# A change to a kernel

A Trainium2 kernel in Tile. Each change is traced through the code before it is run; then its result is given, and at the end why.

## The inputs

From the reference program:

~~~python
D_MODEL = 1024
BATCH = 1
SEQ = 512
DEPTH = 4
DEC_BATCH = 1
DEC_SEQ = 64
PAST_LEN = 512
CHUNK = 64
N_MIXERS = 3
N_HEADS = 16
N_KV_HEADS = 4
HEAD_DIM = 64
GQA_GROUP = N_HEADS // N_KV_HEADS
WINDOW = 128
WIN_CHUNKS = WINDOW // CHUNK
NUM_BUCKETS = 32
MAX_DISTANCE = 128
CONV_WIDTH = 31
MIX_BLOCK = 128
CMLP_GROUPS = 4
CMLP_DIM = 2 * D_MODEL
D_FF = 2816
FFN_CONV_WIDTH = 3
N_ATTN_LAYERS = (DEPTH + 2) // 3
N_CONV_LAYERS = (DEPTH + 1) // 3
N_CMLP_LAYERS = DEPTH // 3
RMS_EPS = 1e-6
LN_EPS = 1e-5
kernel_name = 'hybrid_chunk_causal_streaming_encoder_step'
~~~

The reference program's inputs, by name, type and shape:

~~~text
x_prompt: float32 [1, 512, 1024]
x_sample: float32 [1, 64, 1024]
cache_attn_k: float32 [2, 1, 128, 4, 64]
cache_attn_v: float32 [2, 1, 128, 4, 64]
state_conv: float32 [1, 1, 30, 1024]
state_ffn_conv: float32 [4, 1, 2, 5632]
rel_bias_table: float32 [32, 16]
norm_gain: float32 [4, 4, 1024]
attn_w_qkv: float32 [2, 1024, 1536]
attn_b_qkv: float32 [2, 1536]
attn_w_o: float32 [2, 1024, 1024]
attn_b_o: float32 [2, 1024]
attn_sinks: float32 [2, 16]
conv_w_pw1: float32 [1, 1024, 2048]
conv_b_pw1: float32 [1, 2048]
conv_w_dw: float32 [1, 31, 1024]
conv_b_dw: float32 [1, 1024]
conv_ln_g: float32 [1, 1024]
conv_ln_b: float32 [1, 1024]
conv_w_pw2: float32 [1, 1024, 1024]
conv_b_pw2: float32 [1, 1024]
cmlp_w_in: float32 [1, 1024, 4096]
cmlp_b_in: float32 [1, 4096]
cmlp_ln_g: float32 [1, 2048]
cmlp_ln_b: float32 [1, 2048]
cmlp_w_s: float32 [1, 4, 128, 128]
cmlp_b_s: float32 [1, 4, 128]
cmlp_w_out: float32 [1, 2048, 1024]
cmlp_b_out: float32 [1, 1024]
ffn_w_up: float32 [4, 1024, 5632]
ffn_w_dw: float32 [4, 3, 5632]
ffn_b_dw: float32 [4, 5632]
ffn_w_down: float32 [4, 2816, 1024]
~~~

## The kernel

This version passes the check below. Parts that the changes do not touch are left out, as marked.

~~~python
from contextlib import ExitStack
import concourse.bass as bass
import concourse.tile as tile
from concourse import mybir
from concourse.masks import make_identity
from concourse._compat import with_exitstack
F32 = mybir.dt.float32
F32R = mybir.dt.float32r
I32 = mybir.dt.int32
AF = mybir.ActivationFunctionType
ALU = mybir.AluOpType
AX = mybir.AxisListType
PSUM = bass.MemoryType.PSUM
DRAM = bass.MemoryType.DRAM
P = 128
D = 1024
KD = 8
NT = 576
HALF = ((0, 256), (256, 320))
FF = 2816
NF = 22
NEG = -1.0e30
APART = 1
CPACKS = (5, 4, 4, 4, 4, 4, 3, 3)
CORDER = (
    "R0 H2 R08 y0 R1 y1 R2 t1 H2 t0 i1 h2 g1 y2 r1 i0 l2 b1 C1 l2 g0 h2 d1 r0 d1 b0 x2 v0 l2 v1 l2 d0 x2 d03 C0 d0 x2 d04 "
    "x2 d0 t2 d1 i2 g2 d1 e1 H3 t2 e1 d1 i2 g2 e1 d1 b2 H3 d1 e0 d1 h3 d1 e0 d12 e0 d1 h3 e0 d12 e0 l32 e1 C2 j0 l3 x3 j1 "
    "l3 d2 x3 d24 x3 t3 H4 d2 i3 d22 x3 d2 H4 d22 h4 d2 e2 l42 e2 d2 H5 h4 d2 e2 l42 e2 g3 H5 y5 t3 r2 h5 x4 j2 v2 l5 i3 l5 "
    "g3 H6 h5 x4 y3 y7 b3 l52 C3 r3 t4 x4 v3 d3 i4 g4 d33 x4 h6 d34 x5 H6 t4 d3 i4 g4 x5 d3 b4 C4 d32 h6 d3 e3 t5 d3 e3 i5 "
# ... lines 30 to 36 stand in the diff
    "m002 n00 i01 l10 S01 e00 S01 l10 x02 e00 m01 e00 m01 e00 t02 m01 f00 i02 m01 h11 n01 r00 a00 S02 g00 a00 e01 t02 S02 "
    "g00 x03 e01 m022 i02 l11 e01 m02 h12 m02 T00 n02 t03 S03 e01 l11 S03 f01 x03 m03 i03 m03 P00 r01 e02 m03 g01 m03 e02 "
    "n03 g01 e02 l12 e03 l12 V00 e03 x10 a012 o002 t03 e03 w00 i03 w00 e03 T01 t10 x10 f03 P01 r03 a03 i10 g03 a03 e02 g03 "
    "f02 h13 r02 a02 g02 a02 T03 l13 g02 T01 P03 t10 S04 P01 T03 l13 S05 i10 V01 m04 m05 P03 m05 T02 o01 m04 o01 S05 n04 "
    "T02 P02 w01 S06 w01 e04 m05 S06 P02 m05 x11 n05 e04 m062 f04 e05 r04 B02 e05 m062 e05 g04 V02 n06 e05 t11 f05 a04 e06 "
    "V03 r05 a05 o02 g05 a05 o02 T04 e06 x11 g05 w022 o032 P04 w03 e06 w03 e06 f06 O00 r06 T05 a06 g06 T04 a06 S07 P05 t11 "
    "g06 S07 P04 m07 S08 i11 T06 m07 i11 V04 m08 P06 V05 m07 T06 m07 o04 o05 S08 n07 o05 m08 o04 x12 P06 w052 e07 m08 e07 "
    "m08 n08 e07 w042 e07 V06 z00 f07 t12 e08 S09 r07 x12 a07 o06 g07 o06 m09 i12 w06 g07 e08 w06 m09 e08 n09 a07 e08 z00 "
    "f08 T07 e09 t12 x13 e09 r08 a08 f09 g08 i12 a08 B03 r09 P07 a09 O01 g08 T07 t13 g09 S102 P07 z01 T08 i13 T09 m10 V07 "
# ... lines 46 to 56 left out
BORDER = {
    "xf": (
# ... lines 59 to 61 left out
        "P0 j0 P2 r0 P0 r0 Z0 j05 P3 j0 P2 j0 P3 r02 J0 r05 P3 v0 R0 x0 Z3 q0 v1 s0 v2 P1 h0 x1 Z2 v3 s1 P1 n0 h1 Z1 x2 n1 "
        "U3 h2 U0 e0 s2 U3 x3 U0 U2 n2 s3 U1 v4 h3 U0 x4 U1 n3 U2 s4 v5 U1 h4 U0 v6 U2 n4 g0 v7 x5 U2 x6 U0 s5 U2 x7 h5 U3 "
        "e1 s6 U1 s7 U3 n5 h6 g0 h7 n6 U3 n7 o0 U1 U3 O0 U1 k02 U0 k02 U1 k02 U0 k02 U1 k0 K0 U0 M0 U2 U3 f0 U2 U3 U2 f1"
    ),
    "vf": (
# ... lines 67 to 69 left out
        "x0 P2 v1 s0 P1 P2 x1 h0 Z2 v2 q0 x2 h1 P1 Z1 n0 s1 n1 s2 U1 h2 e0 U2 U1 n2 U2 v3 U0 x3 U1 U0 v4 s3 U2 v5 h3 g0 x4 "
        "n3 h4 U0 x5 U3 s4 U1 n4 h5 U0 v6 s5 U1 x6 U0 v7 h6 U2 x7 U3 s6 n5 U2 s7 U3 n6 h7 U1 e1 g0 n7 U1 o0 U2 U1 O0 U0 k02 "
        "U3 k02 U0 k02 U3 k02 U0 k0 K0 U3 M0 U2 U3 f0 U2 U3 f1"
    ),
    "fv": (
# ... lines 75 to 77 left out
        "j0 B0 j02 P0 j0 P2 j0 P3 j02 P2 j0 P3 j0 P2 r0 J0 r06 Z3 r02 v0 x0 R0 v1 s0 P0 x1 Z0 q0 v2 h0 Z1 x2 s1 n0 h1 Z2 v3 "
        "h2 n1 s2 U3 e0 U0 U3 U0 x3 U2 e1 U1 s3 U2 h3 U1 n2 g0 n3 U0 v4 U3 x4 U0 v5 U3 s4 x5 U2 h4 U1 v6 s5 U2 n4 h5 U1 x6 "
        "U3 n5 s6 U0 v7 h6 U2 x7 U0 U3 n6 h7 U2 s7 U0 n7 U3 U0 U3 U1 g0 U1 o0 U2 U1 O0 U2 U1"
    ),
    "fm": (
# ... lines 83 to 85 left out
        "P3 j0 P0 j0 Z0 r02 j03 P3 j0 P2 j0 P3 j0 P2 r02 J0 r05 Z2 v0 x0 R0 v1 s0 x1 P1 h0 P3 Z3 v2 q0 x2 s1 P1 n0 h1 Z1 v3 "
        "h2 n1 U0 s2 U4 e0 U0 U4 x3 U1 U3 e1 s3 U1 U3 h3 g0 n2 n3 U1 v4 U4 U1 x4 U0 v5 s4 U4 x5 U0 h4 U5 v6 h5 U2 n4 U5 s5 "
        "U2 n5 U4 v7 U0 U1 x6 U0 x7 s6 U2 U1 h6 U2 h7 U5 n6 U2 s7 n7 U5 U1 g0 U1 o0 U5 U0 O0 U0 k0 U5 k02 U2 k02 U5 k02 U2 "
        "k0 U3 k0 K0 U3 M0 U2 U3 f0 U5 U3 U4 U3 U4 U3 U4 f1"
    ),
    "fa": (
# ... lines 92 to 94 left out
        "P0 j0 Z2 j05 B0 j02 P0 j0 Z0 r05 J0 r04 R0 v0 x0 P3 q0 P1 v1 P3 h0 P1 x1 Z1 s0 n0 h1 P3 v2 Z3 s1 n1 e0 U3 U1 x2 U0 "
        "U1 e1 s2 U0 h2 U4 v3 U2 n2 U4 U2 x3 U1 v4 s3 U0 x4 h3 U4 g0 v5 h4 n3 s4 U2 n4 U3 U0 x5 U2 v6 h5 U0 x6 U2 s5 n5 U1 "
        "s6 U4 v7 h6 U0 x7 U1 n6 U4 s7 U1 h7 g0 n7 U1 o0 U0 U1 O0 U0 k02 U2 k0 U3 k02 U2 k02 U3 k02 U2 K0 U3 M0 U4 U3 f0 U4 "
# ... lines 98 to 131 left out
):
    nc = tc.nc
    V, S, G, T = nc.vector, nc.scalar, nc.gpsimd, nc.tensor
# ... lines 135 to 142 left out
    sp = pool("small", 2)
# ... lines 144 to 149 left out
    def mm_tile(name):
        return mmp.tile([P, 512], F32, tag="mm", name=name)
    def ms_tile(name):
        return msp.tile([P, 512], F32, tag="ms", name=name)
    def h_tile(name, dt=F32R):
        return hp.tile([P, NT], dt, tag="h", name=name)
    def b_tile(name, shape, dt=F32):
        return bp.tile(shape, dt, tag="b", name=name)
    def u_tile(name, shape, dt=F32):
        return up.tile(shape, dt, tag="ub", name=name)
# ... lines 160 to 163 left out
    ident = cp.tile([P, P], F32, tag="ident", name="ident")
    make_identity(nc, ident)
    ident4 = cp.tile([P, 32], F32, tag="ident4", name="ident4")
    by_four = ident.rearrange("p (m s) -> p m s", s=4)
    G.tensor_tensor(ident4, by_four[:, :, 0], by_four[:, :, 1], ALU.add)
    for q in (2, 3):
        G.tensor_tensor(ident4, ident4, by_four[:, :, q], ALU.add)
    ones = cp.tile([P, P], F32, tag="ones", name="ones")
    G.memset(ones, 1.0)
    thirty2 = cp.tile([P, 1], F32, tag="thirty2", name="thirty2")
    G.memset(thirty2, 1.0 / 32)
    def columns(name, pieces, n, tile_pool=None, tag="ct", bufs=2):
        pt = ms_tile(f"{name}_ps")
        ct = (tile_pool or sp).tile([P, n], F32, tag=tag, bufs=bufs, name=name)
        at, group, used, stage = 0, [], 0, None
# ... lines 179 to 189 left out
        for a in starts:
# ... lines 191 to 199 left out
            T.transpose(pt[:, a : a + m], stage[:m], ident[:m, :m])
        S.copy(ct, pt[:, :n])
# ... lines 202 to 205 left out
    def staged(name, load, shape):
# ... lines 207 to 210 left out
        names = " ".join("abc"[: len(shape)])
# ... lines 212 to 217 left out
    def split_weights(stage, eng=V):
# ... lines 219 to 221 left out
        for a in range(0, n, WCUT):
            e = min(n, a + WCUT)
            S.copy(hi[:, a:e], st[:, a:e])
# ... lines 225 to 240 left out
    def mm3(ps, items, start=0, stop=None):
        n = len(items)
        for i in range(start, n if stop is None else stop):
# ... lines 244 to 247 left out
    def bank(name, m=P, n=512):
        made = []
        def get():
            if not made:
                made.append(mm_tile(name)[:m, :n])
            return made[0]
        return get
    class Product:
        def __init__(self, bank, items, w=0):
# ... lines 257 to 268 left out
    def finish(parts):
        for part in parts:
            if part:
                for product in part[0]:
                    product.all()
                part[1]()
    def rsqrt_steps(name, ps, n, scale, eps):
        def narrow(tag, dt=F32):
            return sp.tile([P, 5], dt, tag=f"rq_{tag}", name=f"{name}_{tag}")[:, :n]
        v, b = narrow("v"), narrow("b", I32)
        y = b.bitcast(F32)
        t, u, z, w, o, s1, s2 = (narrow(tag) for tag in ("t", "u", "z", "w", "o", "s1", "s2"))
        return o, [
            lambda: V.tensor_scalar(v, ps, scale, eps, ALU.mult, ALU.add),
            lambda: V.tensor_scalar(b, v.bitcast(I32), -0.5, 1597463007.0, ALU.mult, ALU.add),
            lambda: V.tensor_tensor(t, y, y, ALU.mult),
            lambda: V.scalar_tensor_tensor(u, t, -0.5 * 0.375, v, ALU.mult, ALU.mult),
            lambda: V.scalar_tensor_tensor(z, u, 1.5 * 0.375, y, ALU.add, ALU.mult),
            lambda: V.tensor_tensor(s1, z, z, ALU.mult),
            lambda: V.scalar_tensor_tensor(s2, s1, 1.0 / 0.375**2, v, ALU.mult, ALU.mult),
            lambda: V.scalar_tensor_tensor(w, s2, 10.0 / 3.0, s2, ALU.subtract, ALU.mult),
            lambda: V.scalar_tensor_tensor(o, w, 5.0, z, ALU.add, ALU.mult),
# ... lines 291 to 296 left out
    class RowSums:
        def __init__(self, name, hf, ps=None):
            self.ps, self.hf, self.first = ms_tile(f"{name}_c") if ps is None else ps, hf, True
        def add(self, parts, last, weight=None):
            columns = [(0, P, 0, 0), (0, P, 1, P)] + [(0, 64, 2, 256), (64, 64, 2, 192)] * self.hf
            ops = [(t, c) for t in parts for c in columns]
            for q, (t, (o, m, j, a)) in enumerate(ops):
                T.matmul(self.ps[o : o + m, j : j + 1], t[:, a : a + m], (ones if weight is None else weight)[:, :1], start=self.first, stop=(last and q >= len(ops) - 1 - self.hf))
                self.first = False
        def all(self, parts):
            self.add(parts, True)
            return self.ps[:, : 2 + self.hf]
    def spread(name, r, hf, ps=None, upper=False):
        ps = ms_tile(f"{name}_b") if ps is None else ps
        for j in range(2):
            T.matmul(ps[:, j * P : (j + 1) * P], r[:, j : j + 1].to_broadcast([P, P]), ident, start=True, stop=True)
        if hf == 1:
            a = 64 * upper
            T.matmul(ps[:, 256:320], r[a : a + 64, 2:3].to_broadcast([64, P]), ident[a : a + 64, a : a + 64], start=True, stop=True)
        return ps[:, : HALF[hf][1]]
    def half(t, hf):
        a, n = HALF[hf]
        return t[:, a : a + n]
    class Squares:
        def __init__(self, name, acc, hf, apart, new=w_tile):
            self.name, self.acc, self.hf, self.apart, self.new = name, half(acc, hf), hf, apart, new
            self.n, self.parts, self.rows = 0, [self.acc], None
        def add(self, src, eng=None):
            def square(q):
                if eng:
                    eng.tensor_tensor(q, src, src, ALU.mult)
                else:
                    S.activation(q, src, AF.Square)
            if self.n == 0:
                square(self.acc)
            else:
                q = self.new(f"{self.name}_sq{self.n}", [P, 320])[:, : HALF[self.hf][1]]
                square(q)
                if self.n < KD - self.apart:
                    G.tensor_tensor(self.acc, self.acc, q, ALU.add)
                else:
                    self.parts.append(q)
            self.n += 1
        def begin(self):
            self.rows = RowSums(self.name, self.hf)
            self.rows.add(self.parts[:-1], False)
            self.parts = self.parts[-1:]
        def sums(self):
# ... lines 345 to 349 left out
    class BankSums:
        def __init__(self, name, acc, hf, new, tag=ms_tile):
            self.name, self.acc, self.hf, self.new, self.tag = name, half(acc, hf), hf, new, tag
            self.n, self.parts, self.ps = 0, [], None
        def add(self, src):
            q = self.new(f"{self.name}_sq{self.n + len(self.parts)}", [P, 320])[:, : HALF[self.hf][1]]
            S.activation(q, src, AF.Square)
            self.parts.append(q)
        def flush(self):
            if self.ps is None:
                self.ps = self.tag(f"{self.name}_c")
            for q in self.parts:
                g = 32 * (self.n % 4)
                T.matmul(self.ps[g : g + 32, : HALF[self.hf][1]], ones[:, :32], q, start=(self.n < 4), stop=(self.n >= 4))
                self.n += 1
            self.parts = []
        def copy(self):
            S.copy(self.acc, self.ps[:, : HALF[self.hf][1]])
        def sums(self):
            rows = RowSums(self.name, self.hf, self.ps)
            rows.add([self.acc], True, thirty2)
            return self.ps[:, : 2 + self.hf]
    x = [xp.tile([P, NT], F32, tag=f"x{t}", name=f"x{t}") for t in range(KD)]
    class Norm:
        def __init__(self, i, s):
# ... lines 375 to 377 left out
            self.hi = [h_tile(f"{n}_hi{t}") for t in range(KD)]
            self.lo = [h_tile(f"{n}_lo{t}") for t in range(KD)]
            self.acc = cp.tile([P, NT], F32, tag="accx", name=f"{n}_acc")
            self.R = cp.tile([P, NT], F32, tag="R", name=f"{n}_R")
            self.r, self.sq = [None, None], [None, None]
        def high(self, t, hf):
            S.activation(half(self.hi[t], hf), half(x[t], hf), AF.Copy, scale=gain(self.i, self.s, t))
        def low(self, t, hf):
            V.scalar_tensor_tensor(half(self.lo[t], hf), half(x[t], hf), gain(self.i, self.s, t), half(self.hi[t], hf).bitcast(F32), ALU.mult, ALU.subtract)
        def square(self, t, hf, eng=None):
            if self.sq[hf] is None:
                if (self.i, self.s) == (layers[0], 0):
                    self.sq[hf] = Squares(f"{self.name}_{hf}", self.acc, hf, 0)
                else:
                    self.sq[hf] = BankSums(f"{self.name}_{hf}", self.acc, hf, w_tile, ms_tile if hf else mm_tile)
            self.sq[hf].add(half(x[t], hf), *(eng,) * (eng is not None))
        def rms_steps(self, hf):
            self.r[hf], steps = rsqrt_steps(f"{self.name}_{hf}", self.sq[hf].sums(), 2 + hf, 1.0 / D, 1e-6)
            return steps
        keep = False
        def spread(self, hf):
            S.copy(half(self.R, hf), spread(f"{self.name}_{hf}", self.r[hf], hf, self.sq[hf].ps))
# ... lines 400 to 403 left out
        def pair(self, k, hf):
            return half(self.hi[k], hf), half(self.lo[k], hf)
        def products(self, w, hf):
            return [((w[0][:, k], w[1][:, k]), self.pair(k, hf)) for k in range(KD)]
        def tokens(self, k, a, n):
            return self.hi[k][:, a : a + n], self.lo[k][:, a : a + n]
    class Output:
        def __init__(self, i, s, bias=None):
            self.i, self.s, self.bias = i, s, bias
            self.name = f"o{i}_{s}"
            self.y = [h_tile(f"{self.name}_y{m}", F32) for m in range(KD)]
            acc = cp.tile([P, NT], F32, tag="accy", name=f"{self.name}_acc")
            self.final = (i, s) == (layers[-1], 3)
            self.sq = [Squares(f"{self.name}_0", acc, 0, APART, u_tile), Squares(f"{self.name}_1", acc, 1, OPART, u_tile) if self.final else BankSums(f"{self.name}_1", acc, 1, u_tile)]
            self.r, self.left = [None, None], []
        def psum(self, m, hf):
            return mm_tile(f"{self.name}_p{m}_{hf}")[:, : HALF[hf][1]]
        def evacuate(self, m, hf, ps, first, last, square=True):
            ys = half(self.y[m], hf)
            if not first:
                V.tensor_tensor(ys, ps, ys, ALU.add)
            elif self.bias is not None:
                S.activation(ys, ps, AF.Identity, bias=self.bias[:, m : m + 1])
            else:
                S.copy(ys, ps)
            if last and square:
                self.sq[hf].add(ys)
                if self.final:
                    S.activation(ys, ys, AF.Copy, scale=gain(self.i, self.s, m))
        def scale_steps(self, hf):
            self.r[hf], steps = rsqrt_steps(f"{self.name}_{hf}", self.sq[hf].sums(), 2 + hf, 1.0 / D, 1e-6)
            return steps
        def block(self, name, wchunk, per, kt, first, last, tail=4, m0=0):
            for m0 in range(m0, KD, per):
# ... lines 438 to 442 left out
                for hf in range(2):
                    for m in range(m0, m0 + per):
                        if hf and last and m0 >= KD - tail:
                            self.left.append((m, items(m, hf)))
                            continue
# ... lines 448 to 462 left out
    def between(out, n, begun):
        kind = "f" if out.s == 3 else "v" if out.i % 3 == 1 else "x"
# ... lines 465 to 467 left out
        at = {}
        def part(hf, j):
            made = parts[hf]
            while sum(len(p[0]) for p in made) <= j:
                made.append(next(begun[len(made)]))
            return [q for p in made for q in p[0]][j]
        def times(*key):
            k = at[key] = at.get(key, -1) + 1
# ... lines 476 to 481 left out
        def do(kind, t):
            hf = int(kind.islower())
            ys, xs = half(out.y[t], hf), half(x[t], hf)
            if kind == "L":
                evacuations[t] = late[t]()
            elif kind == "E":
                evacuations[t](square=False)
            elif kind == "Q":
                out.sq[1].add(half(out.y[out.left[t][0]], 1))
            elif kind == "G":
                out.sq[1].flush()
            elif kind == "F":
                out.sq[1].copy()
            elif kind in "DI":
                chains["cj"["DI".index(kind)]] = out.scale_steps("DI".index(kind))
            elif kind in "BO":
                chains["rk"["BO".index(kind)]] = n.rms_steps("BO".index(kind))
            elif kind in "cjrk":
                chains[kind].pop(0)()
            elif kind in "dJ":
                hf = "dJ".index(kind)
                rb[hf] = spread(f"{out.name}_{hf}", out.r[hf], hf, out.sq[hf].ps)
            elif kind == "w":
                load(t)
            elif kind == "l":
                lows[t].pop(0)()
            elif kind in "Vv":
                V.tensor_tensor(ys, rb[hf], ys, ALU.mult)
            elif kind in "Xx":
                V.scalar_tensor_tensor(xs, ys, gain(out.i, out.s, t), xs, ALU.mult, ALU.add)
            elif kind in "Hh":
                n.high(t, hf)
            elif kind in "Ss":
                n.square(t, hf)
            elif kind in "Nn":
                n.low(t, hf)
            elif kind in "Ag":
                n.sq[hf].flush()
            elif kind in "ao":
                n.sq["ao".index(kind)].copy()
            elif kind in "RK":
                hf = "RK".index(kind)
                rb[n, hf] = spread(f"{n.name}_{hf}", n.r[hf], hf, n.sq[hf].ps)
            elif kind in "qM":
                hf = "qM".index(kind)
                S.copy(half(n.R, hf), rb[n, hf])
            elif kind == "P":
                part(0, t).early(times("P", t))
            elif kind == "Z":
                part(0, t).late()
            elif kind == "U":
                part(1, t).step(times("U", t))
# ... lines 534 to 541 left out
    def after(out):
        xo = {}
        def turned(name, src, b, c):
            n = 128 if b < 4 else 64
            pt = mm_tile(name)
            for t in range(4):
                T.transpose(pt[:n, t * P : (t + 1) * P], src[c * 4 + t][:, b * P : b * P + n], ident)
            return pt[:n]
        def turn(b, c):
            xo[b, c] = b_tile(f"xo{b}_{c}", [P, 512])[: 128 if b < 4 else 64]
            S.copy(xo[b, c], turned(f"xo{b}_{c}_p", x, b, c))
        def store(b, c, pt):
# ... lines 554 to 557 left out
            if b == 4:
                q = b_tile(f"yo{b}_{c}", [P, 512])[:n]
                S.activation(q, pt, AF.Copy, scale=r)
                G.tensor_tensor(o, q, o, ALU.add)
            else:
                V.scalar_tensor_tensor(o, pt, r, o, ALU.mult, ALU.add)
# ... lines 564 to 604 left out
    def turn_x(pieces, blocks):
        for b in blocks:
            n = 128 if b < 4 else 64
            for c in range(2):
                pt = mm_tile(f"xt{b}_{c}")
                for t in range(4):
                    T.transpose(pt[:, t * P : t * P + n], pieces[b, c][:n, t * P : (t + 1) * P], ident[:n, :n])
                for t in range(4):
                    (V.tensor_copy if t % 2 else S.copy)(x[c * 4 + t][:, b * P : b * P + n], pt[:, t * P : t * P + n])
    FBLK = ((0, 2), (2, 4), (6, 4), (10, 4), (14, 4), (18, 4))
    def ffn(i):
# ... lines 616 to 619 left out
        fo = sp.tile([P, 2, 2, 44], F32, tag="fo", bufs=1, name=f"f{i}_fo")
# ... lines 621 to 623 left out
        def pair(p):
            n = f"f{i}_{p}"
            ws = []
            for q in range(2):
                ws.append(wload(f"{n}_w{q}", w_up, 0, KD, q * FF + p * P, P, lo_eng(p)))
# ... lines 629 to 636 left out
            for hf in range(2):
                ps = [bank(f"{n}_p{hf}{q}", n=HALF[hf][1]) for q in range(2)]
                def evacuate(hf=hf, ps=ps):
                    if hf == 0:
                        begin()
                    for q in range(2):
                        b = 2 + hf * 256
                        V.tensor_tensor(ub[q][:, b : b + 256], ps[q]()[:, :256], h.R[:, hf * 256 : hf * 256 + 256], ALU.mult)
                        if hf == 1:
                            V.tensor_tensor(ub[q][:, 516:580], ps[q]()[:, 256:320], h.R[:, 512:576], ALU.mult)
                yield [Product(ps[q], h.products(ws[q], hf)) for q in range(2)], evacuate
            cv = [None, None]
            for q in range(2):
# ... lines 650 to 654 left out
                V.scalar_tensor_tensor(y, ub[q][:, 1:579], ct[:, 1, c : c + 1], y, ALU.mult, ALU.add)
                V.scalar_tensor_tensor(y, ub[q][:, 0:578], ct[:, 0, c : c + 1], y, ALU.mult, ALU.add)
                cv[q] = y
            S.activation(cv[0], cv[0], AF.Gelu_apprx_tanh)
            am = w_tile(f"{n}_a", [P, NT])
            V.tensor_tensor(am[:, 0:512], cv[0][:, 0:512], cv[1][:, 0:512], ALU.mult)
            V.tensor_tensor(am[:, 512:576], cv[0][:, 514:578], cv[1][:, 514:578], ALU.mult)
            a_hi[p] = b_tile(f"{n}_ah", [P, NT], F32R)
            a_lo[p] = b_tile(f"{n}_al", [P, NT], F32R)
            S.copy(a_hi[p], am)
            V.tensor_tensor(a_lo[p], am, a_hi[p].bitcast(F32), ALU.subtract)
        def block(b):
            k0, nk = FBLK[b]
            last = b == len(FBLK) - 1
            def wchunk(m0):
                return wload(f"f{i}_d{b}_{m0}", w_down, k0, nk, m0 * P, 256)
            def kt(k, hf):
                return half(a_hi[k0 + k], hf), half(a_lo[k0 + k], hf)
# ... lines 673 to 689 left out
        for s, dst in ((0, p_ffn_conv), (1, s_ffn_conv)):
            pt = ms_tile(f"f{i}_fo{s}")
            T.transpose(pt[:88, :P], fo[:, s].rearrange("p t c -> p (t c)"), ident)
            rows = sp.tile([88, P], F32, tag="forow", bufs=1, name=f"f{i}_fr{s}")
            S.copy(rows, pt[:88, :P])
            nc.sync.dma_start(dst[i, 0].rearrange("w (c p) -> (w c) p", p=P), rows)
    rel = []
    def relative_bias():
# ... lines 698 to 701 left out
        oh = b_tile("onehot_sb", [32, LT])
        nc.sync.dma_start(oh, onehot)
        pb = ms_tile("bias_ps")
        T.matmul(pb[:16, :LT], table, oh, start=True, stop=True)
        bsb = b_tile("bias_sb", [16, LT])
# ... lines 707 to 713 left out
    def attention(i, j, late=False):
# ... lines 715 to 719 left out
        ct = sp.tile([P, 18], F32, tag="ct", name=f"{n}_ct")
        vb = sp.tile([P, 256], F32, tag="mix", name=f"{n}_vb")
        sink = sp.tile([P, 2, 16], F32, tag="sink", name=f"{n}_sink")
        nsink = sp.tile([P, 2, 16], F32, tag="nsink", name=f"{n}_nsink")
        vt = [b_tile(f"{n}_v{c}", [P, 2, 256]) for c in range(3)]
        ks = b_tile(f"{n}_ks", [P, 2, 192])
        def constants():
# ... lines 727 to 731 left out
            pt = ms_tile(f"{n}_ctp")
            T.transpose(pt[:, :18], rows, ident[:18, :18])
            S.copy(ct, pt[:, :18])
# ... lines 735 to 743 left out
            ck = b_tile(f"{n}_ck", [P, 256])
            nc.sync.dma_start(ck, cache_attn_k[j, 0].rearrange("w h d -> w (h d)"))
            nc.sync.dma_start(vt[2][:, 1], cache_attn_v[j, 0].rearrange("w h d -> w (h d)"))
            ptc = ms_tile(f"{n}_ckp")
            for p in range(2):
                T.transpose(ptc[:, p * P : (p + 1) * P], ck[:, p * P : (p + 1) * P], ident)
            S.copy(ks[:, :, 0:128], ptc[:, :256].rearrange("p (a b) -> p a b", a=2))
# ... lines 751 to 753 left out
        def project(name, w, hf, bias, prompt, sample):
            ps = bank(name, n=HALF[hf][1])
            def evacuate():
                for dst, a, e in ((prompt, 0, 256), (sample, 256, 320))[: 1 + hf]:
                    V.tensor_tensor(dst, ps()[:, a:e], h.R[:, hf * 256 + a : hf * 256 + e], ALU.mult)
                    S.activation(dst, dst, AF.Identity, bias=bias)
            return Product(ps, h.products(w, hf)), evacuate
        kt = [b_tile(f"{n}_k{p}", [P, 512]) for p in range(2)]
# ... lines 762 to 764 left out
        def value(b):
            m = 128 if b < 4 else 64
            ps = bank(f"{n}_vp{b}", m, 256)
            def evacuate():
                r = h.r[b // 2] if b < 4 else h.r[1]
                c = b % 2 if b < 4 else 2
                V.scalar_tensor_tensor(vtok(b), ps(), r[:m, c : c + 1], vb[:m], ALU.mult, ALU.add)
            return Product(ps, [(h.tokens(k, b * P, m), (wv[k // 4][0][:, k % 4], wv[k // 4][1][:, k % 4])) for k in range(KD)], 1), evacuate
# ... lines 773 to 776 left out
        def keys():
            for p in range(2):
                wk.append(wload(f"{n}_wk{p}", w_qkv, 0, KD, 1024 + p * P, P, V if late else lo_eng(0)))
# ... lines 780 to 793 left out
        pk = ms_tile(f"{n}_kop")
        for p in range(2):
            T.transpose(pk[:, p * P : (p + 1) * P], kt[p][:, 384:512], ident)
            T.transpose(pk[:64, 256 + p * P : 256 + (p + 1) * P], ks[:, p, 128:192], ident)
        S.copy(ko[:, 0], pk[:, :256])
        S.copy(ko[:64, 1], pk[:64, 256:512])
# ... lines 800 to 805 left out
        qt, qs = {}, b_tile(f"{n}_qs", [P, 2, 4, 64])
# ... lines 807 to 812 left out
        def query_weights(p, g):
            def load(st):
                for s in range(2):
                    c = p * 512 + s * 256 + g * 64
                    nc.sync.dma_start(st[:, :, s * 64 : s * 64 + 64], rows_cols(w_qkv, 0, KD, c, 64))
            split((p, g), f"{n}_wq{p}{g}", load, [KD, P])
        def query(p, g):
            hf = len(turns.setdefault((p, g), []))
            ps = mm_tile(f"{n}_qp{p}{g}{hf}")[:, : HALF[hf][1]]
# ... lines 822 to 828 left out
        def query_turn(p, g):
            hf = turned[p, g]
            turned[p, g] += 1
            if hf == 0:
                qt[p, g] = b_tile(f"{n}_q{p}{g}", [P, 512])
            for dst, a, e in parts_of(p, g, hf):
                V.tensor_tensor(dst, turns[p, g][hf][:, a:e], h.R[:, hf * 256 + a : hf * 256 + e], ALU.mult)
# ... lines 836 to 843 left out
        def load_bias(group):
            p, c = divmod(group, 2)
            bt = [b_tile(f"{n}_bt{group}{s}", [P, 2, 256]) for s in range(2)]
# ... lines 847 to 849 left out
            bs = b_tile(f"{n}_bs{group}", [P, 2, 192])
# ... lines 851 to 860 left out
        class Unit:
# ... lines 862 to 870 left out
            def next(self, kind):
                k = self.at.get(kind, 0)
# ... lines 873 to 876 left out
            def narrow(self, tag):
                return sp.tile([P, 4], F32, tag=tag, bufs=3, name=f"{self.name}_{tag}")[:, : self.nh]
# ... lines 879 to 884 left out
            def scores(self):
# ... lines 886 to 891 left out
                for s in range(2):
                    ro = slice(64 * s, 64 * s + 64)
                    ps = mm_tile(f"{self.name}_sp{k}{s}")[:, :nk]
# ... lines 895 to 901 left out
            def maxima(self):
                j, ps, bias = self.left.pop(0)
                V.tensor_tensor_reduce(out=self.sc(j), in0=ps, in1=bias, scale=0.125, scalar=NEG, op0=ALU.add, op1=ALU.max, accum_out=self.mx[:, j : j + 1])
            def shift(self):
                self.nm, self.es = self.narrow("nm"), self.narrow("es")
                V.scalar_tensor_tensor(self.by_s(self.nm), self.by_s(self.mx), -1.0, self.of_sink(nsink), ALU.mult, ALU.min)
                V.tensor_tensor(self.by_s(self.es), self.of_sink(sink), self.by_s(self.nm), ALU.add)
# ... lines 909 to 915 left out
            def reciprocals(self):
                self.ri = self.narrow("ri")
                V.tensor_tensor(self.es, self.es, self.den, ALU.add)
# ... lines 919 to 925 left out
            def turn(self):
# ... lines 927 to 930 left out
                pp = ms_tile(f"{self.name}_tp{k}")
                for j in range(nh):
                    T.transpose(pp[:kn, j * P : (j + 1) * P], self.sc(j)[:, k * P : k * P + kn], ident)
                self.turned.append((pp, kn))
            def keep(self):
# ... lines 936 to 938 left out
                S.copy(pT[:kn, : nh * P], pp[:kn, : nh * P])
                self.pT.append((pT, kn))
            def values(self):
                p, b, w = self.p, self.b, self.nh // 2 * P
                self.po = mm_tile(f"{self.name}_o")
# ... lines 944 to 951 left out
            def columns(self, kind):
                q = self.next(kind)
                w = 64 if self.smp else P
                return (self.p, 2 * self.c + q), self.po[:, q * w : (q + 1) * w], slice(self.b * P, self.b * P + w)
            def high(self):
# ... lines 957 to 959 left out
                S.copy(o_hi[o][:, at], src)
# ... lines 961 to 971 left out
        def output_tile(p):
            return lambda k, hf: (half(o_hi[p, k], hf), half(o_lo[p, k], hf))
# ... lines 974 to 981 left out
        def output_sum(m):
            hf = summed.get(m, 0)
            summed[m] = hf + 1
            V.tensor_scalar(half(out.y[m], hf), first_half[m][hf], out.bias[:, m : m + 1], None, ALU.add)
# ... lines 986 to 990 left out
        def do(kind, at):
# ... lines 992 to 997 left out
            elif kind == "B":
                load_bias(at)
            elif kind == "O":
                split(("o", at), *output_load(0, 2 * at))
            elif kind == "z":
                lows["o", at].pop(0)()
            elif kind == "Y":
                output_product(at)
            elif kind == "y":
# ... lines 1007 to 1024 left out
    def conv_module(i, j):
        n = f"v{i}"
        rows = lambda a, k: (a[j].rearrange("(c p) -> c p", p=P), k)
        packs, at = [], 296
# ... lines 1029 to 1037 left out
        V.tensor_copy(pm.rearrange("p (r s) -> p r s", s=4), ident.rearrange("p (s r) -> p r s", s=4))
        pps = ms_tile(f"{n}_tp_ps")
        T.matmul(pps[:, : at - 296], pm, ct[:, 296:at], start=True, stop=True)
        tp = sp.tile([P, at - 296], F32, tag="tp", bufs=1, name=f"{n}_tp")
        S.copy(tp, pps[:, : at - 296])
        stt = columns(f"{n}_st", [(state_conv[j, 0].rearrange("w (c p) -> (w c) p", p=P), 240)], 240, tag="mix").rearrange("p (w c) -> p w c", c=8)
        gl, po = {}, []
        halves, place = {}, {}
        ngain = sp.tile([P, 8], F32, tag="ngain", bufs=1, name=f"{n}_ngain")
        V.tensor_scalar(ngain, ct[:, 24:32], -1.0, None, ALU.mult)
        ds = {}
        yield
        def weights_in(c, q, eng):
            return wload(f"{n}_{c}_w{q}", conv_w_pw1[j], 0, KD, q * D + c * P, P, eng)
        def begin_gated(c):
            g = gl[c] = b_tile(f"{n}_{c}_glu", [P, 636])
            G.memset(g[:, 0:30], 0.0)
            G.tensor_copy(g[:, 542:572], stt[:, :, c])
        class Gated:
            def __init__(self, c, hf, ws):
                self.c, self.hf, self.m = c, hf, f"{n}_{c}"
                self.ps = [bank(f"{self.m}_p{hf}{q}", n=HALF[hf][1]) for q in range(2)]
                self.products = [Product(self.ps[q], h.products(ws[q], hf)) for q in range(2)]
            def turn(self):
                self.t = []
                for q in range(2):
                    self.t.append(up.tile([P, 320], F32, tag="ub", name=f"{self.m}_t{self.hf}{q}")[:, : HALF[self.hf][1]])
                    V.tensor_tensor(self.t[q], self.ps[q](), half(h.R, self.hf), ALU.mult)
            def sigmoid(self):
                S.activation(self.t[1], self.t[1], AF.Sigmoid, bias=ct[:, 8 + self.c : 9 + self.c])
            def gate(self):
                c, g = self.c, gl[self.c]
                for to, a, e in ((30, 0, 256), (572, 256, 320))[: 1 + self.hf]:
                    to += 256 * self.hf * (a == 0)
                    V.scalar_tensor_tensor(g[:, to : to + e - a], self.t[0][:, a:e], ct[:, c : c + 1], self.t[1][:, a:e], ALU.add, ALU.mult)
# ... lines 1073 to 1076 left out
        def pointwise(c):
# ... lines 1078 to 1082 left out
            for hf in range(2):
                half_ = Gated(c, hf, ws)
                if hf:
                    halves[c] = [None, half_]
                    place.update({(kind, c): 1 for kind in "tig"})
                yield half_.products, half_.all
        cuts = ((0, 256), (256, NB))
        class Tile:
# ... lines 1091 to 1099 left out
            def copies(self):
                w = NB + self.te - 4
                self.cp = [b_tile(f"{self.m}_g{q}", [P, w]) for q in range(4)]
# ... lines 1103 to 1116 left out
            def vector(self):
                k, w, g = self.tap("d")
                if k == self.te:
                    self.cv = b_tile(f"{self.m}_cv", [P, NB])
                    S.activation(self.cv, g, AF.Identity, bias=ct[:, 16 + self.c : 17 + self.c], scale=w)
                else:
                    V.scalar_tensor_tensor(self.cv, g, w, self.cv, ALU.mult, ALU.add)
            def tensor(self):
                k = self.k["e"]
                self.k["e"] += 1
                if k == 0:
                    self.pc = [mm_tile(f"{self.m}_pc{z}") for z in range(2)]
                for z, (a, e) in enumerate(cuts):
                    for q in range(4):
                        T.matmul(
                            self.pc[z][32 * q : 32 * q + 32, : e - a], self.dg[q][:, k], self.cp[q][:, a + 4 * k : e + 4 * k],
                            start=(k == 0), stop=(self.c < 4 and k == self.packs - 1),
                        )
            def tensor_end(self):
                pc = self.pc
# ... lines 1137 to 1146 stand in the diff
                c, g = self.c, self.g
                if c % 2 == 0:
                    po.append(sp.tile([30, 2, 256], F32, tag="mix", name=f"{n}_po{c}"))
                self.pt = pt = ms_tile(f"{self.m}_ro")
                T.transpose(pt[:30, 0:P], g[:, 512:542], ident)
                T.transpose(pt[:30, P : 2 * P], g[:, 606:636], ident)
            def rows(self):
                c, pt = self.c, self.pt
                S.copy(po[c // 2][:, :, (c % 2) * P : (c % 2 + 1) * P], pt[:30, : 2 * P].rearrange("p (a b) -> p a b", a=2))
# ... lines 1156 to 1175 stand in the diff
                for at, d in enumerate(ds.values()):
                    T.matmul(ps[hf], ones, half(d, hf), start=(at == 0), stop=(at == len(ds) - 1))
            yield
            for hf in range(2):
                S.mul(half(about, hf), ps[hf], -1.0 / (len(ds) * P))
            yield
            for d in ds.values():
                V.tensor_tensor(d, d, about, ALU.add)
            yield
        squared = set()
# ... lines 1186 to 1192 left out
        about = b_tile(f"{n}_about", [P, NT])
        sums = []
        tiles, ws, out_ws, lows, steps = {}, {}, {}, {}, []
        def tile_of(c):
            if c not in tiles:
                tiles[c] = Tile(c)
            return tiles[c]
        stages = []
        def load(*args):
            name, w, k0, nk, c0, ncol = args
            stages.append(staged(name, lambda st: nc.sync.dma_start(st, rows_cols(w, k0, nk, c0, ncol)), [nk, ncol]))
        def split(key, weights):
            n0 = len(pending)
            weights.append(split_weights(stages.pop(0), None))
            lows.setdefault(key, []).extend(pending[n0:])
# ... lines 1208 to 1216 stand in the diff
                    steps.append(spread(f"{h.name}_1", h.r[1], 1))
                else:
                    S.copy(half(h.R, 1), steps.pop())
            elif kind in "mnu":
                if kind == "m":
                    steps.append(centre())
                next(steps[0])
            elif kind == "H":
                q = asked[c] = asked.get(c, -1) + 1
                load(f"{n}_{c}_w{q}", conv_w_pw1[j], 0, KD, q * D + c * P, P)
            elif kind == "h":
                split(c, ws.setdefault(c, []))
            elif kind == "l":
                lows[c].pop(0)(V)
            elif kind == "W":
                load(f"{n}_w2{c}", conv_w_pw2[j], 0, KD, c * P, P)
            elif kind == "O":
                split(("o", c), out_ws.setdefault(c, []))
            elif kind == "o":
                lows["o", c].pop(0)(V)
            elif kind == "x":
                hs = halves.setdefault(c, [])
                if not hs:
                    begin_gated(c)
                if not hs or not hs[-1].products:
                    hs.append(Gated(c, len(hs), ws[c]))
                hs[-1].products.pop(0).all()
            elif kind in "tig":
# ... lines 1245 to 1250 stand in the diff
                    "b": t.vector, "C": t.copies, "d": t.vector, "e": t.tensor, "y": t.diagonals, "w": t.tensor_end,
                    "j": t.join, "r": t.state, "v": t.rows, "z": t.square, "q": t.squares,
                }[kind]()
        with tc.manual_schedule(engines=CONV_ENGINES):
            for step in CORDER.split():
                count, step = (int(step[2:]) if step[2:] else 1), step[:2]
                for _ in range(count):
                    do(step[0], int(step[1]))
        out = Output(i, 1, ct[:, 40:48])
        c_hi = [h_tile(f"{n}_chi{c}") for c in range(KD)]
        c_lo = [h_tile(f"{n}_clo{c}") for c in range(KD)]
        def wchunk(m0):
            if m0 in out_ws:
                return out_ws[m0][0]
            return wload(f"{n}_w2{m0}", conv_w_pw2[j], 0, KD, m0 * P, P)
        def kt(k, hf):
            return half(c_hi[k], hf), half(c_lo[k], hf)
# ... lines 1268 to 1279 stand in the diff
                dm, d2, vr, dr[hf] = (sp.tile([P, 3], F32, tag=tag, name=f"{n}_{tag}{hf}")[:, :nb] for tag in ("dm", "d2", "vr", "dr"))
                r, steps_ = rsqrt_steps(f"{n}_s{hf}", vr, nb, 1.0 / D, 1e-5)
                rb[hf] = r
                chains.append([
                    lambda dm=dm, s1=s1: V.tensor_scalar(dm, s1, 1.0 / D, None, ALU.mult),
                    lambda dm=dm, s1=s1, d2=d2: V.tensor_tensor(d2, dm, s1, ALU.mult),
                    lambda vr=vr, s2=s2, d2=d2: V.tensor_tensor(vr, s2, d2, ALU.subtract),
                    *steps_,
                    lambda dm=dm, r=r, t=dr[hf]: V.tensor_tensor(t, dm, r, ALU.mult),
                ])
            run_all(chains[0])
            def spread_both(hf):
                ps = [ms_tile(f"{n}_rd{hf}")] if hf == 0 else [mm_tile(f"{n}_rd{hf}{q}") for q in range(2)]
                for q, to in enumerate((rb, dr)):
                    at = 256 * q * (hf == 0)
                    db[hf, q] = spread("", to[hf], hf, ps[-q * hf][:, at : at + HALF[hf][1]], True)
            spread_both(0)
            work = []
            def centred(c, hf):
                t = w_tile(f"{n}_n{c}{hf}", [P, 320])[:, : HALF[hf][1]]
                V.tensor_tensor(t, db[hf, 0], half(ds[c], hf), ALU.mult)
# ... lines 1301 to 1303 left out
                S.activation(t, t, AF.Silu, bias=ct[:, 32 + c : 33 + c], scale=ngain[:, c : c + 1])
                S.copy(half(c_hi[c], hf), t)
# ... lines 1306 to 1309 left out
            def low():
                t, c, hf = work.pop(0)
                V.tensor_tensor(half(c_lo[c], hf), t, half(c_hi[c], hf).bitcast(F32), ALU.subtract)
            def products(ms, hf, k):
                for m in ms:
# ... lines 1315 to 1317 left out
                    mm3(po[m, hf], [((wh[:, q], wl[:, q]), kt(q, hf)) for q in range(KD)], k, k + 1)
# ... lines 1319 to 1322 left out
            todo = [(c, hf) for hf in range(2) for c in range(KD)]
            for q in range(2 * KD + LNLAG):
# ... lines 1325 to 1332 left out
                if 0 <= q < KD:
                    products(range(4), 0, q)
                elif q >= KD:
                    products(range(OUTER), 1, q - KD)
                if q == KD - 1 + EV:
                    evacuate(range(4), 0)
            evacuate(range(OUTER), 1)
            for m in range(OUTER, 4):
                for k in range(KD):
                    products([m], 1, k)
                evacuate([m], 1)
        out.sq[1].flush()
# ... lines 1345 to 1347 left out
    def chunk_mlp(i, j):
# ... lines 1349 to 1351 left out
        wsT = sp.tile([P, 4, P], F32, tag="mix", name=f"{n}_wsT")
        wss = w_tile(f"{n}_wss", [P, 4, P])
        nc.sync.dma_start(wss, cmlp_w_s[j].rearrange("g i j -> i g j"))
        pt = ms_tile(f"{n}_wsp")
        for g in range(4):
            T.transpose(pt[:, g * P : (g + 1) * P], wss[:, g], ident)
        S.copy(wsT, pt.rearrange("p (g i) -> p g i", g=4))
        G.memset(wsT[64:128, :, 0:64], 0.0)
        bsb = sp.tile([P, 4, P], F32, tag="mix", name=f"{n}_bsb")
        nc.sync.dma_start(bsb, dram(cmlp_b_s[j], 0, [[0, P], [128, 4], [1, 128]]))
        wsum = sp.tile([P, 4, P], F32, tag="mix2", bufs=1, name=f"{n}_wsum")
        pt = ms_tile(f"{n}_wsump")
        T.matmul(pt, ones, wsT.rearrange("p g i -> p (g i)"), start=True, stop=True)
        S.copy(wsum, pt.rearrange("p (g i) -> p g i", g=4))
        yield
        v = {}
        stats = sp.tile([P, 5, 4, 6], F32, tag="bn", bufs=1, name=f"{n}_bn")
        for c in range(4):
            for b in range(5):
                v[b, c] = b_tile(f"{n}_v{b}{c}", [P, 512])
        def v_cols(c):
# ... lines 1373 to 1378 left out
            for hf, blocks in enumerate(((0, 1), (2, 3, 4))):
                ps, products = {}, []
                for b in blocks:
                    m = 128 if b < 4 else 64
                    ps[b] = bank(f"{n}_vp{c}{b}", m, 256)
                    products.append(Product(ps[b], [(h.tokens(k, b * P, m), (wv[k // 4][0][:, k % 4], wv[k // 4][1][:, k % 4])) for k in range(KD)], 1))
                def evacuate(hf=hf, blocks=blocks, ps=ps):
                    for b in blocks:
# ... lines 1387 to 1389 left out
                        V.scalar_tensor_tensor(vs, ps[b](), h.r[hf][:m, rc : rc + 1], bias[:m], ALU.mult, ALU.add)
# ... lines 1391 to 1399 left out
        mv = sp.tile([P, 5, 2], F32, tag="mv", bufs=1, name=f"{n}_mv")
# ... lines 1401 to 1405 left out
        nm = sp.tile([P, 5], F32, tag="nm5", bufs=1, name=f"{n}_nm")
# ... lines 1407 to 1415 left out
        for c in range(4):
# ... lines 1417 to 1420 left out
            G.tensor_tensor(vo, vo, bb, ALU.add)
# ... lines 1422 to 1425 left out
        def u_tile(c):
            m = f"{n}_u{c}"
            w = wload(f"{m}_w", w_in, 0, KD, c * P, P)
            us[c] = u = up.tile([P, NT], F32, tag="ub", name=m)
            for hf in range(2):
                ps = mm_tile(f"{m}_p{hf}")[:, : HALF[hf][1]]
                mm3(ps, [((w[0][:, k], w[1][:, k]), h.pair(k, hf)) for k in range(KD)])
                V.tensor_tensor(half(u, hf), ps, half(h.R, hf), ALU.mult)
            S.activation(u, u, AF.Gelu_apprx_tanh, bias=ct[:, c : c + 1])
        def gate_tile(c):
            m, g, u = f"{n}_u{c}", c // 4, us[c]
            gate = up.tile([P, NT], F32, tag="ub", name=f"{m}_g")
            shift = sp.tile([P, P], F32, tag="shift", name=f"{m}_t")
            V.scalar_tensor_tensor(shift, wsum[:, g], ct[:, 40 + c : 41 + c], bsb[:, g], ALU.mult, ALU.add)
            gain_ = ct[:, 24 + c : 25 + c]
            cc = slice((c % 4) * P, (c % 4 + 1) * P)
            for hf in range(2):
                pg = mm_tile(f"{m}_g{hf}")
# ... lines 1444 to 1448 left out
                V.scalar_tensor_tensor(
                    blocks(gate[:, hf * 256 : hf * 256 + 256]), blocks(pg[:, :256]), gain_, shift[:, None, :].to_broadcast([P, 2, P]), ALU.mult, ALU.add
                )
                if hf:
                    V.scalar_tensor_tensor(gate[:, 512:576], pg[:, 256:320], gain_, shift[:, 0:64], ALU.mult, ALU.add)
            G.tensor_tensor(u, u, gate, ALU.mult)
            a_tile = (lambda name: w_tile(name, [P, NT], F32R)) if c < 8 else (lambda name: b_tile(name, [P, NT], F32R))
            a_hi[c], a_lo[c] = a_tile(f"{m}_ah"), a_tile(f"{m}_al")
            S.copy(a_hi[c], u)
            V.tensor_tensor(a_lo[c], u, a_hi[c].bitcast(F32), ALU.subtract)
        MBLK = ((0, 2), (2, 2), (4, 2), (6, 2), (8, 4), (12, 4))
        def block(b):
# ... lines 1461 to 1465 left out
            def kt(k, hf):
                return half(a_hi[k0 + k], hf), half(a_lo[k0 + k], hf)
            out.block(f"{n}_o{b}", wchunk, per, kt, b == 0, last, tail=8)
        b = 0
        for c in range(16 + MLAG):
            if c < 16:
                u_tile(c)
# ... lines 1473 to 1483 left out
    def first(h, begun, constants):
# ... lines 1485 to 1492 left out
        for t in range(KD):
# ... lines 1494 to 1498 left out
        for t in range(KD):
            h.square(t, 0, G)
# ... lines 1501 to 1510 left out
        for t in range(KD):
            h.high(t, 1)
            h.low(t, 1)
            h.square(t, 1)
# ... lines 1515 to 1517 left out
    for at, i in enumerate(layers):
# ... lines 1519 to 1568 left out
~~~

## The check

Each version is built for the chip and then run in the instruction-level simulator with its race detector on. The run must end, and the outputs must be finite and agree with the reference within bounds. A version can fail by a data race, a semaphore race, a deadlock, NaN or inf, wrong values, a read of memory that it has not written, or a refusal by the build. The simulator fills memory that was never written with NaN and refuses most reads of bytes that still belong to an earlier tile. Tile gives a tile its slot at its first write; tiles of one tag take their slots in the order in which the code first writes them, while other ready work may be reordered; a deadlock over slots is found when the kernel is built. The race detector takes semaphore waits and drains, with what follows from them, as order. Queue order serves between TensorE's matmuls and transposes, except in the row-tile case below; on another engine it does not order a compute instruction's write after an earlier compute instruction's read, whatever the distance. It also counts as data races, when nothing orders them, two engines on one PSUM bank and 32-partition quadrant, reads included; two matmuls from different row tiles of one tiling mode into one bank and quadrant; and two Pool instructions in which different Q7 cores both read or both write the same 16 partitions, the cores being counted from each operand's start partition. A wait on an engine's compute instruction covers its earlier compute instructions. Most reads of SBUF or PSUM bytes last written under another tensor's name are refused, padding included.

## Change 1, to the kernel above

~~~diff
--- before.py
+++ after.py
@@ -30,7 +30,7 @@
     "g5 y4 e3 l62 e3 l62 r4 H7 j3 x5 v4 d43 H7 d4 m0 d4 h7 d4 l72 d4 W0 x5 n1 d42 u0 x6 h7 l7 z1 l7 z3 t5 W1 q1 d4 q3 z0 i5 "
     "d4 q0 z2 g5 x6 d4 b5 C5 d4 d5 r5 t6 q2 v5 d5 i6 x6 g6 d54 x6 O0 d54 e4 O1 t6 e4 d5 i6 g6 e5 d52 e5 d5 o0 e5 o0 o1 W2 "
     "e5 o1 d4 w5 b6 y6 d6 e4 W3 j5 e4 d6 z5 d6 w4 d6 C6 d6 x7 j4 d6 z4 d6 x7 d63 x7 d6 t7 d6 i7 g7 d6 x7 O2 d64 e6 O3 t7 d6 "
-    "i7 e6 g7 o2 b7 e6 o2 d7 q4 C7 d7 w6 d7 r7 d7 r6 d7 q5 v6 j6 v7 d7 z6 d7 q6 d76 e7 d72 e7 d7 e7 d72 w7 o32 j7 z7 q7 K0"
+    "i7 e6 g7 o2 b7 e6 o2 d7 q4 C7 d7 w6 d7 r7 d7 r6 d7 q5 v6 j6 v7 d7 z6 d7 q6 d76 e7 d72 e7 d7 e7 d72 w7 o32 j72 z72 q72"
 )
 AORDER = (
     "h00 l002 x00 h01 x00 t00 l01 i00 l01 B00 B01 x01 t00 h02 i00 l022 x01 t01 i01 h03 l03 S00 l03 S00 x02 m002 t01 h10 "
@@ -1137,10 +1137,13 @@
                 T.matmul(pc[0][:, :256], ident, about[:, :256], start=False, stop=True)
                 T.matmul(pc[1][:, :256], ident, about[:, 256:512], start=False, stop=False)
                 T.matmul(pc[1][:, 286:350], ident, about[:, 512:], start=False, stop=True)
-            def join(self):
-                d = b_tile(f"{self.m}_d", [P, NT])
-                ds[self.c] = d
+            def join(self, hf=None):
+                if hf != 1:
+                    ds[self.c] = b_tile(f"{self.m}_d", [P, NT])
+                d = ds[self.c]
                 for z, b, a, e in ((0, 0, 0, 256), (1, 0, 256, 512), (1, 286, 542, NB)):
+                    if hf not in (None, z):
+                        continue
                     t0 = a - 30 * (a == 542)
                     V.tensor_tensor(d[:, t0 : t0 + e - a], self.pc[z][:, b : b + e - a], self.cv[:, a:e], ALU.add)
             def state(self):
@@ -1156,20 +1159,25 @@
                 if c % 2:
                     for s, dst in ((0, p_conv), (1, s_conv)):
                         nc.sync.dma_start(dst[j, 0][:, (c // 2) * 256 : (c // 2 + 1) * 256], po[c // 2][:, s])
-            def square(self):
-                self.sq = u_tile(f"{self.m}_sq", [P, NT])
-                S.activation(self.sq, ds[self.c], AF.Square)
-            def squares(self):
+            def square(self, hf=None):
+                if hf != 1:
+                    self.sq = u_tile(f"{self.m}_sq", [P, NT])
+                part = (lambda t: t) if hf is None else (lambda t: half(t, hf))
+                S.activation(part(self.sq), part(ds[self.c]), AF.Square)
+            def squares(self, hf=None):
                 if not squared:
                     sums.append(mm_tile(f"{n}_sums"))
                 for z, (a, e) in enumerate(((0, 256), (256, NT))):
+                    if hf not in (None, z):
+                        continue
                     for at, t in enumerate((ds[self.c], self.sq)):
                         g = 64 * z + 32 * at
                         T.matmul(
                             sums[0][g : g + 32, : e - a], ones[:, :32], t[:, a:e],
                             start=(not squared), stop=(len(squared) == KD - 1),
                         )
-                squared.add(self.c)
+                if hf != 0:
+                    squared.add(self.c)
         def centre():
             ps = [mm_tile(f"{n}_f{hf}")[:, : HALF[hf][1]] for hf in range(2)]
             for hf in range(2):
@@ -1208,9 +1216,7 @@
             del pending[n0:]
         asked = {}
         def do(kind, c):
-            if kind == "K":
-                S.activation(sp.tile([P, 1], F32, tag="mu", name=f"{n}_silu"), ones[:, :1], AF.Silu)
-            elif kind == "R":
+            if kind == "R":
                 if c == 0:
                     r_steps.pop(0)()
                 elif c == 1:
@@ -1245,6 +1251,10 @@
                 at = place.get((kind, c), 0)
                 place[kind, c] = at + 1
                 {"t": Gated.turn, "i": Gated.sigmoid, "g": Gated.gate}[kind](halves[c][at])
+            elif kind in "jzq" and c == KD - 1:
+                at = place.get((kind, c), 0)
+                place[kind, c] = at + 1
+                {"j": Tile.join, "z": Tile.square, "q": Tile.squares}[kind](tile_of(c), at)
             else:
                 t = tile_of(c)
                 {
@@ -1268,12 +1278,14 @@
         with tc.manual_schedule(engines={*ENGINES, mybir.EngineType.Activation}):
             rb, db, chains, dr = {}, {}, [], {}
             both = b_tile(f"{n}_both", [P, 320])
+            ps = ms_tile(f"{n}_both_t")
             for hf in range(2):
-                S.copy(both[64 * hf : 64 * hf + 64, : HALF[hf][1]], sums[0][64 * hf : 64 * hf + 64, : HALF[hf][1]])
-            ps = ms_tile(f"{n}_both_t")
-            for q in range(2):
-                T.transpose(ps[:, q * P : (q + 1) * P], both[:, q * P : (q + 1) * P], ident)
-            T.transpose(ps[:, 320:384], both[64:128, 192:320], ident[64:128, 64:128])
+                b = slice(64 * hf, 64 * hf + 64)
+                S.copy(both[b, : HALF[hf][1]], sums[0][b, : HALF[hf][1]])
+                for q in range(2 + hf):
+                    a = q * P if q < 2 else 192
+                    T.transpose(ps[:, q * P + 64 * hf : q * P + 64 * hf + 64], both[b, a : a + P], ident[b, b])
+            S.activation(sp.tile([P, 1], F32, tag="mu", name=f"{n}_silu"), ones[:, :1], AF.Silu)
             for hf in range(2):
                 nb = 2 + hf
                 s1, s2 = (ps[:, : nb * P].rearrange("p (b c) -> p b c", c=P)[:, :, at + 64 * hf] for at in (0, 32))
~~~

### Trace

1. The hunks, in order.
- CORDER: `j7 z7 q7 K0` becomes `j72 z72 q72`; each step runs twice and `K0` goes.
- `join(hf)`: tile `d` (tag "b", [128, 576]) is made on the first call and written by halves from `pc[0]`, `pc[1]`.
- `square(hf)`, `squares(hf)`: `sq` (tag "ub") is written by halves; the matmuls into bank `sums[0]` (tag "mm") split by `z`; `squared.add` moves to the second call.
- `do`: kind "K" is removed; kinds j, z, q with `c == 7` count through `place`.
- Tail: `ps = ms_tile(both_t)` moves up; the copies into `both` interleave with five 64-row transposes into `ps`; the Silu on a [128, 1] tile of tag "mu" moves after them.

2. Parsing. `count = int(step[2:])` gives 2 for `j72`, and `step[:2]` gives `j7`. The order is j(0), j(1), z(0), z(1), q(0), q(1). Are the keys ("j", 7), ("z", 7), ("q", 7) preset? The only printed preset is `place.update({(kind, c): 1 for kind in "tig"})`, so they begin at 0. The test `kind in "jzq" and c == KD - 1` leaves tiles 0 to 6 on the old dictionary, with `hf=None`. No other `j7`, `z7` or `q7` stands in the printed CORDER.

3. `join`. With hf = 0 only z = 0 runs: `d[:, 0:256]` from `pc[0][:, 0:256]`. With hf = 1 both z = 1 entries run. The first writes `d[:, 256:512]` from `pc[1][:, 0:256]`. The second has a = 542, t0 = 512; NB is left out, but `pc[1][:, 286:350]` and NT = 576 give 606, so it writes `d[:, 512:576]`. These are the same three VectorE instructions in the same order as before. `if hf != 1` makes the tile once.

4. `square`. `half(t, 0)` is columns 0:256 and `half(t, 1)` is 256:576, so the two activations cover all 576 columns of `sq`. Each reads only columns that `join` wrote under the name `d`; both are SBUF operands on ScalarE, ordered by Tile's semaphores on `d`.

5. `squares`. Do the flags survive the split? The order has q1, q3, q0, q2, q4, q5, q6 before `q72`, so `len(squared)` is 7 at q(0). Then `start=(not squared)` is False and `stop` is True for g = 0 and g = 32, columns 0:256. `if hf != 0` holds back the add, so q(1) also sees 7: start False, stop True, g = 64 and g = 96, columns 0:320. `if not squared` is false both times, so no second bank is taken. All four matmuls contract over 128 rows, as before, and the sums are unchanged.

6. The moved Silu. It reads `ones[:, :1]`, written by `G.memset(ones, 1.0)`, and writes a tile of tag "mu" that no printed line reads. Its ScalarE neighbours are the second `S.copy` into `both` and the later Silu of `centred`; it shares no bytes with them. The removed `K0` carried only a wait on `ones` and a slot. The Trainium skill, "ScalarE: Activation LUTs", states that the back end places a table load before each activation that needs one, so only timing moves.

7. The copies. hf = 0 writes `both[0:64, 0:256]`; hf = 1 writes `both[64:128, 0:320]`. Each reads `sums[0]` after TensorE's writes, a pair of two engines on one tensor's bank, which Tile serialises.

8. The transposes, by hand; each takes a [64, 128] input and gives a [128, 64] output.
- hf 0, q 0: `both[0:64, 0:128]` to `ps[:, 0:64]`.
- hf 0, q 1: `both[0:64, 128:256]` to `ps[:, 128:192]`.
- hf 1, q 0: `both[64:128, 0:128]` to `ps[:, 64:128]`.
- hf 1, q 1: `both[64:128, 128:256]` to `ps[:, 192:256]`.
- hf 1, q 2: a = 192, `both[64:128, 192:320]` to `ps[:, 320:384]`.

Every read lies inside what the copies wrote. `ident[b, b]` starts on the partition of its input. The old full transposes put partition p of `both` in column q·128 + p, and the new ones fill the same columns.

9. The readers. `s1, s2` take column `at + 64 * hf` of each 128-block. For hf = 0 these are columns 0, 128 and 32, 160. For hf = 1 they are 64, 192, 320 and 96, 224, 352. All are written in step 8; columns 256:320 stay unwritten and no index reaches them. The values would match.

10. Row tiles on one bank. `ms_tile` is `[P, 512]` F32, 2048 bytes a partition, one bank. The Trainium skill, "TensorE: Matmul & The Clock Gate", states that a transpose is a matmul and that the row position comes from the operands' start partition. The hf 0 transposes have 64 rows from partition 0, the hf 1 transposes 64 rows from partition 64: two row tiles of the same 64-row mode. All five write partitions 0 to 127, so all four quadrants of the one bank. Before the change two 128-row transposes and one 64-row transpose at partition 64 wrote this bank, so no two row tiles of one mode met.

11. Is (hf 0, q 1) ordered before (hf 1, q 0) by more than the queue? Both are TensorE instructions on disjoint columns, and Tile gives such a pair queue order only, which the check rejects across row tiles. The other route is a chain through ScalarE. The transpose (hf 1, q 0) waits on the second `S.copy`. That copy waits on the q(1) matmuls into `sums[0]`, which TensorE issues before all five transposes. Does it also wait on the hf 0 transposes? They read `both[0:64]`, the copy writes `both[64:128]`, so no byte is shared. `sums[0]` and `ps` are both live, so they lie in different banks and no bank edge joins them. The wait on ScalarE therefore covers only TensorE work older than the transposes. No drain or wait is printed between the two groups.

12. The consequence. The Trainium skill, "PSUM — Partial Sum Buffer", states that different row tiles may not use one bank at the same time, that software must order them, and that such writes into one bank and quadrant raised the collision error. The check counts exactly this pair as a data race, whatever the timing of the run.

13. Remaining places. The moved `ms_tile` call takes its slot at the first transpose, and no other "ms" tile is first written in between. The count of "ms", "mm", "b", "ub" and "mu" tiles is the same as before, so slots and space do not change. The lines after the printed part of `centred` are left out.

14. Weighing. Steps 2 to 9 close: indices, flags and values hold, and nothing new is read unwritten. One fault stands, from steps 10 to 12: transposes from rows 0:64 and rows 64:128 write one bank and the same quadrants with only queue order between them. It arises on every schedule. It would vanish only if Tile tracked `both` as a whole tile, making the second copy wait on the hf 0 transposes, and the printed lines show disjoint partitions. The forecast is a data race on the bank of `both_t`, met at the first hf 1 transpose.

Verdict before the run: it fails with a data race (chance of passing: 12 in 100).

### Result

The version failed with a data race.

~~~text
PsumBankConflict: PSUM bank conflict (core 0): PE WRITE(v1_both_t_9953) and the earlier PE WRITE(v1_both_t_9953) both use PSUM bank 6, partitions 0-31, and nothing orders them: the earlier instruction is PE instruction #5678 and engine PE is only synchronized with PE instructions through #5676. PSUM collision: two Tensor Engine matmuls from different row tiles (stationary operands at SBUF partitions 0 and 64, tiling mode 64x128) write the same PSUM bank quadrant (partitions 0-127 and 0-127) without ordering. The PE array runs different row tiles of one tiling mode concurrently; on trn2 this is NRT error 1004 (PSUM_COLLISION) at 4 or more fp32 columns per matmul and silently wrong sums at 1-2 columns.
Prior Instruction I-9956 :  PE Matmult out=[dt.float32@v1_both_t_9953_set+128:[[512, 128], [1, 64]]] in=[dt.float32@ident_93_set:[[128, 64], [1, 64]], dt.float32@v1_both_9952_set+128:[[320, 64], [1, 128]]] start_tensor_calc=True stop_tensor_calc=True is_transpose=True tile_size=(64, 128) tile_position=(0, 0) 
Current Instruction I-9958 :  PE Matmult wait:S[Activation_49]>=723 out=[dt.float32@v1_both_t_9953_set+64:[[512, 128], [1, 64]]] in=[dt.float32@ident_93_set+8256:[[128, 64], [1, 64]], dt.float32@v1_both_9952_set+20480:[[320, 64], [1, 128]]] start_tensor_calc=True stop_tensor_calc=True is_transpose=True tile_size=(64, 128) tile_position=(64, 0) 
~~~

## Trying a fix

Steps 10 to 12 found this: #5678 is the tile (0, 0) transpose into v1_both_t at column 128, I-9958 the tile (64, 0) transpose at column 64, both in bank 6. Each row tile needs its own bank, which leaves the interleaving intact.

~~~diff
--- before.py
+++ after.py
@@ -1279,5 +1279,5 @@
             rb, db, chains, dr = {}, {}, [], {}
             both = b_tile(f"{n}_both", [P, 320])
-            ps = ms_tile(f"{n}_both_t")
+            ps = [ms_tile(f"{n}_both_t{hf}") for hf in range(2)]
             for hf in range(2):
                 b = slice(64 * hf, 64 * hf + 64)
@@ -1285,9 +1285,9 @@
                 for q in range(2 + hf):
                     a = q * P if q < 2 else 192
-                    T.transpose(ps[:, q * P + 64 * hf : q * P + 64 * hf + 64], both[b, a : a + P], ident[b, b])
+                    T.transpose(ps[hf][:, q * P + 64 * hf : q * P + 64 * hf + 64], both[b, a : a + P], ident[b, b])
             S.activation(sp.tile([P, 1], F32, tag="mu", name=f"{n}_silu"), ones[:, :1], AF.Silu)
             for hf in range(2):
                 nb = 2 + hf
-                s1, s2 = (ps[:, : nb * P].rearrange("p (b c) -> p b c", c=P)[:, :, at + 64 * hf] for at in (0, 32))
+                s1, s2 = (ps[hf][:, : nb * P].rearrange("p (b c) -> p b c", c=P)[:, :, at + 64 * hf] for at in (0, 32))
                 dm, d2, vr, dr[hf] = (sp.tile([P, 3], F32, tag=tag, name=f"{n}_{tag}{hf}")[:, :nb] for tag in ("dm", "d2", "vr", "dr"))
                 r, steps_ = rsqrt_steps(f"{n}_s{hf}", vr, nb, 1.0 / D, 1e-5)
~~~

The two live tiles occupy different banks, so the row tiles never meet, and each half reads only columns its own transposes wrote. The new risk is one more "ms" tile. With two slots, likely the pool's size, `rd0` can take the bank of `both_t0`, whose readers are all in `chains[0]`, issued before it; `both_t1` and `rd0` then need the two slots the old pair needed. A second hidden fault remains possible but looks unlikely. Chance of passing: 89 in 100.

The patched version passed the check.

The pass confirms that a second "ms" tile closes the fault, and that the two tiles and `rd0` get their slots without a deadlock; it does not show that all three are live at once. The pool's size of two slots was a guess at left-out lines, which the pass does not prove. The patch cures the fault on the modelled rules, as it was not run on a chip. It adds no wait between the row tiles and keeps the whole change, at the price of one more PSUM tile.

## Why change 1 failed

The deciding rule is in the message and in step 12: different row tiles of one tiling mode must not write one bank and quadrant at once, and software must order them. Before the change only one 64-row transpose wrote this bank; the other two used 128 rows, so no two row tiles of one mode met.

A chip would be harmed if the writes overlap in time: the message reports error 1004 at four or more fp32 columns, and these write 64 (not run on a chip).

The trace in hindsight. The forecast was right. Steps 10 and 11 decided it: step 10 found two row tiles of the 64-row mode on one bank, and step 11 named the very pair of the message. Step 3 took NB = 606 by inference from left-out lines, step 2 rested on the one printed preset of `place` (CORDER itself is printed whole), and step 11 on how Tile tracks `both`. The result settles step 14's doubt: PE was covered only through #5676, so the second copy did not wait on the last hf 0 transpose. Steps 3 to 9 fit the pass of the patched version, which keeps those indices.

To carry over. When a 128-row transpose or matmul is split into pieces whose operands start at different partitions, check whether pieces of the same tiling mode write one PSUM bank and quadrant. Disjoint columns and TensorE queue order do not protect them; a separate live PSUM tile per row tile does, and so does a real wait between the two groups.
